# A change to a kernel

A Trainium2 kernel in raw Bass. Each change is traced through the code before it is run; then its result is given, and at the end why.

## The inputs

From the reference program:

~~~python
D_MODEL = 2048
BATCH = 1
SEQ = 256
DEPTH = 1
CONV_CH = 1024
CONV_K = 31
N_HEADS = 8
QK_NOPE = 128
QK_ROPE = 64
V_HEAD = 128
QK_HEAD = QK_NOPE + QK_ROPE
Q_LORA = 768
KV_LORA = 512
ATTN_CH = N_HEADS * V_HEAD
MIX_WIDTH = CONV_CH + ATTN_CH
IN_COLS = 2 * CONV_CH + Q_LORA + KV_LORA + QK_ROPE
ROPE_THETA = 10000.0
Q_BLOCK = 128
D_FF = ((8 * D_MODEL // 3 + 255) // 256) * 256
EPS = 1e-6
POOL_WIDTH = D_MODEL // 2
POOL_WINDOWS = (2, 4, 8, 16)
POOL_GROUP = POOL_WIDTH // len(POOL_WINDOWS)
LRU_WIDTH = D_MODEL // 2
LRU_HEADS = 8
LRU_HEAD_DIM = LRU_WIDTH // LRU_HEADS
CONV_WIDTH = 4
LRU_C = 8.0
MIX_WIDTH_2 = POOL_WIDTH + LRU_WIDTH
IN_PROJ_WIDTH = POOL_WIDTH + 2 * LRU_WIDTH
PEER_HEADS = 8
PEER_N_KEYS = 128
PEER_N_EXPERTS = PEER_N_KEYS * PEER_N_KEYS
PEER_D_KEY = 256
PEER_HALF = PEER_D_KEY // 2
PEER_TOPK = 16
PEER_CHUNK = 128
_drawn_inputs = setup_inputs
def setup_inputs(seed=0):
    out = dict(first_inputs(seed))
    for name, value in second_inputs(seed + 1).items():
        if name != "x":
            out[name + "_2"] = value
    return out
def setup_inputs(seed=0):
    import zlib
    import numpy as np
    out = dict(_drawn_inputs(seed))
    spreads = {}
    factors = {'conv_ln_b': 3.154,
     'norm1_g_2': 3.928,
     'pool_b_2': 7.617,
     'pool_scale_2': 18.987,
     'conv_b_2': 12.506,
     'gate_a_b_2': 64.0,
     'gate_x_b_2': 50.406,
     'norm2_g_2': 30.272,
     'norm_f_g_2': 7.851}
    for name, (base, spread) in spreads.items():
        noise = np.random.default_rng([zlib.crc32(name.encode()), seed]).standard_normal(out[name].shape)
        drawn = base * np.exp(spread * noise) if base else spread * noise
        out[name] = __import__('jax').numpy.asarray(drawn.astype(out[name].dtype))
    for name, factor in factors.items():
        out[name] = (out[name] * factor).astype(out[name].dtype)
    return out
~~~

## The kernel

This version passes the check below. Parts that the changes do not touch are left out, as marked.

~~~python
from contextlib import ExitStack
import numpy as np
import concourse.bass as bass
from concourse import mybir
ALU = mybir.AluOpType
ACT = mybir.ActivationFunctionType
AX = mybir.AxisListType
F32 = mybir.dt.float32
F32R = mybir.dt.float32r
I32 = mybir.dt.int32
U32 = mybir.dt.uint32
P = 128
S = 256
TT = S // P
D = 2048
DT = D // P
CONV_CH = 1024
CT = CONV_CH // P
CONV_K = 31
HEADS = 8
NOPE, ROPE, VH = 128, 64, 128
QK = NOPE + ROPE
QLT = 768 // P
KVT = 512 // P
# ... lines 25 to 28 left out
SCALE = float(QK) ** -0.5
MASKED = -1e30
POOL_WINDOWS = (2, 4, 8, 16)
WMAX = max(POOL_WINDOWS)
# ... lines 33 to 36 left out
TOPK = 16
# ... lines 38 to 40 left out
HROWS = PH * TOPK
# ... lines 42 to 57 left out
ROW_AT = {what: j for j, what in enumerate(ROW_ORDER)}
# ... lines 59 to 61 left out
    before, uses, count, plan = {}, {}, {}, []
# ... lines 63 to 72 left out
        before[b] = (user, count[user])
    return plan
ROW_PLAN = row_buffers()
RING = 4
UNIT = 2048
KU = 8
CG = 256
# ... lines 80 to 86 stand in the diff
            ("keys", 2, False), ("out2", 16, True)]
    unit, piece, plain, free, loads = {}, {}, {}, [], []
    n_piece = n_plain = 0
    for name, n, split in seq:
        unit[name], piece[name], plain[name] = len(free), n_piece, n_plain
        for _ in range(n):
# ... lines 93 to 95 left out
                free.append((True, n_piece))
            else:
                n_plain += 1
# ... lines 99 to 105 stand in the diff
ADDED = ("post", "postf", "n2")
LATE = ("ffn", "n1", "n2")
SPLITS = {"in1": 0, "out1": 4, "ffn": 8, "in2": 16, "out2": 24}
# ... lines 109 to 116 left out
def param_columns():
    at, col = {}, 0
# ... lines 119 to 123 left out
def build(nc, A, out):
    PC, NPARAM = param_columns()
    n_param_dmas = sum(len(t) for t in PARAM_TILES)
    with ExitStack() as ctx:
        def sem(name):
            return ctx.enter_context(nc.semaphore(name))
        base = -(-nc.sbuf_base // 64) * 64
        place = {}
        at = base
# ... lines 133 to 136 left out
        def sb(name, region, start, shape, dt=F32):
            return nc.alloc_sbuf_tensor_at(name, shape, dt, offset=place[region] + 4 * start)
        raw = sb("raw", "raw", 0, [P, RING, UNIT])
        whi = sb("whi", "whi", 0, [P, 4, KU, P], F32R)
        wlo = sb("wlo", "wlo", 0, [P, 4, KU, P], F32R)
        x_split = sb("x_split", "xhi", 0, [P, DT, 2, S], F32R)
        xhi, xlo = x_split[:, :, 0, :], x_split[:, :, 1, :]
        res = sb("res", "res", 0, [P, DT, S])
        tmp = sb("tmp", "tmp", 0, [P, DT, S])
        mix = sb("mix", "mix", 0, [P, DT, S])
# ... lines 147 to 154 left out
        ident = keep("ident", [P, P])
        ones = keep("ones", [P, P])
        rotT = keep("rotT", [P, P])
# ... lines 158 to 161 left out
        rstd = keep("rstd", [P, S])
        small = keep("small", [P, 64])
        x_stat = keep("x_stat", [P, 6])
        halfpi = keep("halfpi", [P, 1])
# ... lines 166 to 177 left out
        conv_a = sb("conv_a", "arena", 0, [P, CT, S])
        conv_u = sb("conv_u", "arena", 2048, [P, CT, CPAD + S])
        q_lat = sb("q_lat", "arena", 4336, [P, QLT, S])
# ... lines 181 to 193 stand in the diff
        hhi, hlo = h_split[:, :, 0, :], h_split[:, :, 1, :]
        silu = sb("silu", "arena", 2 * HCH * S, [P, 2, S])
        hid = sb("hid", "arena", 2 * HCH * S + 2 * S, [P, 2, S])
        LPAD = LCONV - 1
# ... lines 198 to 222 left out
        sc = [sb(f"sc{t}", "xhi", t * 2 * PH * NKEY, [P, PH, 2, NKEY]) for t in range(TT)]
# ... lines 224 to 233 left out
        pl_all = ctx.enter_context(nc.psum_tensor("pl", [P, 2048], F32))
        pg_all = ctx.enter_context(nc.psum_tensor("pg", [P, 2048], F32))
        pl = [pl_all[:, n * 512:(n + 1) * 512] for n in range(4)]
        pg = [pg_all[:, n * 512:(n + 1) * 512] for n in range(4)]
# ... lines 238 to 244 left out
        pos_in = sem("pos_in")
        slot_full = [sem(f"slot_full{n}") for n in range(RING)]
# ... lines 247 to 251 left out
        plain_used = sem("plain_used")
        x_hi = sem("x_hi")
        x_lo = sem("x_lo")
        const_ready = sem("const_ready")
        par_T = sem("par_T")
        par_ready = sem("par_ready")
# ... lines 258 to 267 left out
        norm_sum = sem("norm_sum")
        norm_inv = sem("norm_inv")
        norm_rstd = sem("norm_rstd")
        norm_out = sem("norm_out")
        in1_ready = sem("in1_ready")
        u_ready = sem("u_ready")
        conv_step = sem("conv_step")
        mean_sum = sem("mean_sum")
        centred = sem("centred")
        conv_silu = sem("conv_silu")
        q_ready = sem("q_ready")
        kv_ready = sem("kv_ready")
        freq_done = sem("freq_done")
        trig_arg = sem("trig_arg")
        trig_ready = sem("trig_ready")
# ... lines 283 to 288 stand in the diff
        exp_ready = sem("exp_ready")
        prob_ready = sem("prob_ready")
        pT_done = sem("pT_done")
        pT_ready = sem("pT_ready")
        o_done = sem("o_done")
        o_ready = sem("o_ready")
# ... lines 295 to 367 left out
        def landed(unit):
            return 16 * LOADS[unit]
        def sq_count(n, t4):
            return sum(8 if m in WIDE else -(-k // 4) for m, k in NORMS[:n]) + t4 + 1
        def tiles_before(n):
            return sum(k for m, k in NORMS[:n] if m not in LATE)
        def two_tiles(a, g, i=None):
            return a[:, 2 * g:2 * g + 2, :] if i is None else a[:, bass.ds(i * 4 + 2 * g, 2), :]
        def col(name, t=0, n=1):
            return par[:, PC[name] + t:PC[name] + t + n]
        def conv_tap(k, c):
            return col("conv_w_lo", k * CT + c) if k < 16 else col("conv_w_hi", (k - 16) * CT + c)
        def plain(unit, *shape):
            n = int(np.prod(shape))
            v = raw[:, unit % RING, 0:n]
# ... lines 383 to 389 stand in the diff
            return UNIT0[name] + 2 * (g - first)
        block = ctx.enter_context(nc.Block())
        @block.sync
        def _(sp):
            for t in range(TT):
                sp.dma_start(xin[:, t, :], A["x"][0, t * P:(t + 1) * P, :]).then_inc(x_in[t], 16)
            def slot_free(unit, i=None, step=0):
                if unit < RING:
                    return
                split, count = FREE[unit - RING]
                s = w_lo if split else plain_used
                if i is None:
                    sp.wait_ge(s, count)
                else:
                    sp.wait_ge(s, i * step + (count - step))
            def split_unit(unit, src, k=KU):
                dst = raw[:, unit % RING, 0:k * CG].rearrange("p (k c) -> p k c", k=k)
                sp.dma_start(dst, src).then_inc(slot_full[unit % RING], 16)
            def block_of(w, k0, k, cols, c=CG):
                return w[0, k0 * P:(k0 + k) * P, cols:cols + c].rearrange("(k p) c -> p k c", p=P)
# ... lines 410 to 426 left out
            for t, tile in enumerate(PARAM_TILES):
                r = 0
                for name, rows in tile:
                    if name == "conv_w_lo":
                        src = A["conv_w"][0, 0:16, :]
                    elif name == "conv_w_hi":
                        src = A["conv_w"][0, 16:CONV_K, :]
                    else:
                        src = A[name][0]
                        if len(src.shape) == 1:
                            src = src.rearrange("(a n) -> a n", a=1)
                    flat = src.rearrange("a n -> (a n)").rearrange("(r c) -> r c", c=P)
                    sp.dma_start(prow[r:r + rows, t, :], flat).then_inc(par_in, 16)
# ... lines 440 to 442 left out
            sp.dma_start(angle[:].bitcast(I32), A["positions"].broadcast_to([P, S])).then_inc(pos_in, 16)
            for n in range(2, len(IN1_COLS)):
                group(UNIT0["in1"] + 2 * n, A["w_in"], IN1_COLS[n])
            u = UNIT0["kraw"]
            slot_free(u)
            c = 2 * CONV_CH + (QLT + KVT) * P
# ... lines 449 to 454 stand in the diff
                w = plain(u, QLT // 2, 2 * QK)
                for a in range(2):
# ... lines 457 to 467 stand in the diff
                groups(UNIT0[f"down{j}"], 4, [(A["w_down"], a * CG, 2 * CG, t0, n // 2) for a in range(2)])
            for m in range(4):
                u = UNIT0["in2a"] + m
                slot_free(u)
# ... lines 472 to 474 left out
            for n, w in enumerate(("gate_a_w_2", "gate_x_w_2")):
                u = UNIT0["gates"] + n
                slot_free(u)
                sp.dma_start(plain(u, 8, P), A[w][0].rearrange("h p c -> p h c")).then_inc(slot_full[u % RING], 16)
            for n in range(8, 12):
                if n == 11:
                    u = UNIT0["pool"]
                    slot_free(u)
                    sp.dma_start(plain(u, 4, 2, 2 * P), A["pool_w_2"][0].rearrange("g (k p) c -> p g k c", p=P))\
                        .then_inc(slot_full[u % RING], 16)
                group(in2_unit(n), A["w_in_2"], IN2_COLS[n])
            for n, w in enumerate(("peer_keys1_2", "peer_keys2_2")):
                u = UNIT0["keys"] + n
                slot_free(u)
                sp.dma_start(plain(u, PH, P), A[w][0].rearrange("h p c -> p h c")).then_inc(slot_full[u % RING], 16)
            groups(UNIT0["out2"], 4, [(A["w_out_2"], j * CG, 2 * CG, 0, KU) for j in range(2)])
            sp.wait_ge(lru_y, 8)
            sp.dma_start(gain_d[:], A["norm2_g_2"].broadcast_to([P, D])).then_inc(zgain_in, 16)
# ... lines 493 to 512 left out
            def link(ins):
                steps[0] += 1
                ins.then_inc(const_step, 1)
                pool.wait_ge(const_step, steps[0])
# ... lines 517 to 579 left out
        def _(pe):
# ... lines 581 to 605 left out
            def norm_total(n, sq):
                tiles = NORMS[n][1]
                if n:
                    pe.wait_ge(norm_inv, n)
                for t in range(tiles):
                    if t % 4 == 0:
                        pe.wait_ge(norm_sq, sq_count(n, t // 4))
                    last = mm(pnorm, ones[:], sq[:, t, :], start=(t == 0), stop=(t == tiles - 1))
                last.then_inc(norm_sum, 1)
# ... lines 615 to 659 left out
            def two_groups(piece, arriving, name, apart=True):
# ... lines 661 to 677 left out
                for q in range(4):
                    n = piece + q
                    pe.wait_ge(w_lo, n + 1)
                    for x in range(KU):
                        last = mm(pl[q][:, 0:S], wlo[:, n % 4, x, :], x_split[:, x, 0, :], start=False, stop=False,
                                  skip_group_check=True)
# ... lines 684 to 693 left out
            pe.wait_ge(par_ready, 1)
            pe.wait_ge(xn_ready, 8)
            for j in range(2):
                pe.wait_ge(in1_ready, j + 1)
                group(PIECE0["in1"] + 4 * j, PAIRS[j], arriving="in1", apart=False)
# ... lines 699 to 704 stand in the diff
            pe.wait_ge(slot_full[u % RING], landed(u))
            pe.wait_ge(in1_ready, 14)
            for t in range(DT):
# ... lines 708 to 741 stand in the diff
                for a in range(2):
                    for t in range(KVT):
                        mm(pl[n][:, a * S:(a + 1) * S], w[:, t, a, 0:NOPE], kv_lat[:, t, :], start=(t == 0), stop=(t == KVT - 1))
                if n == 2:
                    pe.wait_ge(kv_ready, 4)
                for tt in range(TT):
                    for t in range(KVT):
# ... lines 749 to 793 stand in the diff
            wide_total("post")
            pairs = 0
            for c, (t0, n) in enumerate(CHUNKS):
# ... lines 797 to 956 left out
        def _(act):
            activation = nc.scalar.activation
            def copy(o, i):
                return nc.scalar.activation(o, i, ACT.Copy)
            def four(bank):
                return bank[:].rearrange("p (a b) -> p a b", a=4)
            def two(bank):
                return bank[:].rearrange("p (a b) -> p a b", a=2)
            def norm_squares(n, src, sq):
                tiles = NORMS[n][1]
                for t in range(0, tiles, 4):
                    e = min(t + 4, tiles)
                    activation(sq[:, t:e, :], src[:, t:e, :], ACT.Square).then_inc(norm_sq, 1)
            def norm_root(n):
                act.wait_ge(norm_inv, n + 1)
                if n:
                    act.wait_ge(norm_out, tiles_before(n))
                activation(rstd[:], invms[:], ACT.Sqrt).then_inc(norm_rstd, 1)
            def weights_hi(unit, piece, k=KU, i=None, step=0, halves=(0, 1), after=None, parts=(0, 1)):
                for half in halves:
                    u = unit + half
                    act.wait_ge(slot_full[u % RING], landed(u) if i is None else i * (2 * step) + landed(u))
                    w = raw[:, u % RING, 0:k * CG].rearrange("p (k f c) -> p k f c", k=k, f=2)
                    for f in parts:
                        n = piece + 2 * half + f
                        if after:
                            act.wait_ge(hi_used, after)
                        elif n >= 4:
                            act.wait_ge(piece_used, n - 3 if i is None else i * step + (n - 3))
                        copy(whi[:, n % 4, 0:k, :], w[:, :, f, :]).then_inc(w_hi, 1)
# ... lines 987 to 1001 left out
            for t in range(TT):
                act.wait_ge(x_in[t], 16)
                activation(xsq[:, t, :], xin[:, t, :], ACT.Square, accum_out=x_stat[:, t:t + 1]).then_inc(x_sq, 1)
                for f4 in range(4):
                    n = 4 * t + f4
                    act.wait_ge(x_T, n + 1)
                    copy(res[:, f4 * 4:f4 * 4 + 4, t * P:(t + 1) * P], four(pg[n % 3])).then_inc(res_ready, 1)
# ... lines 1009 to 1012 left out
            copy(par[:], pl[0][:, 0:NPARAM]).then_inc(par_ready, 1)
            weights_hi(UNIT0["in1"], PIECE0["in1"], halves=(0,))
            for t in range(0, DT, 4):
                act.wait_ge(xn_ready, 4 + t // 4 + 1)
                copy(xhi[:, t:t + 4, :], mix[:, t:t + 4, :]).then_inc(x_hi, 1)
            weights_hi(UNIT0["in1"], PIECE0["in1"], halves=(1,))
            def in1_out(g):
                act.wait_ge(piece_used, PIECE0["in1"] + 4 * (g + 1))
                a, b = PAIRS[g % 2]
                if g < 8:
                    j = g // 2
                    if g % 2 == 0:
                        dst, fn = conv_a[:, 2 * j:2 * j + 2, :], ACT.Copy
                    else:
                        dst, fn = sig[:, j % 2], ACT.Sigmoid
                        if j >= 2:
# ... lines 1029 to 1035 stand in the diff
            for g in range(1, len(IN1_COLS)):
                weights_hi(UNIT0["in1"] + 2 * g, PIECE0["in1"] + 4 * g)
                in1_out(g - 1)
# ... lines 1039 to 1079 stand in the diff
            def exponentials(hd):
                b = hd % 2 * 512
                act.wait_ge(s_max, hd + 1)
                if hd >= 2:
                    act.wait_ge(pT_done, hd - 1)
                m = 40 + hd % 2 * 4
                activation(prob[:, b:b + P], score[:, b:b + P], ACT.Exp, bias=small[:, m:m + 1],
# ... lines 1087 to 1117 stand in the diff
                copy(xhi[:, t:t + 4, :], mix[:, t:t + 4, :]).then_inc(x_hi, 1)
            def gains(a, name, norm, g, i=None):
                done = sq_count(NI[norm], g)
                act.wait_ge(norm_sq, done if i is None else i * 2 + done)
                for f in range(2):
                    t = 2 * g + f
                    if i is None:
                        d, gain = a[:, t, :], col(name, t)
                    else:
                        d = a[:, bass.ds(i * 4 + t, 1), :].rearrange("p a b -> p (a b)")
                        gain = par[:, bass.ds(i * 4 + (PC[name] + t), 1)]
                    last = activation(d, d, ACT.Copy, scale=gain)
                last.then_inc(gained, 1)
            def layer(name, turns, copied, ready, src, sq, next_weights):
                u, n = UNIT0[name], PIECE0[name]
                def out(g, i=None):
                    done = n + 6 if g == 0 and i is None else n + 4 * (g + 1)
                    act.wait_ge(piece_used, done if i is None else i * 8 + done)
                    copy(two_tiles(src, g, i), parts(g % 2)[0]).then_inc(copied, 1)
                    act.wait_ge(ready, 3 + g if i is None else i * 2 + (3 + g))
                    activation(two_tiles(sq, g, i), two_tiles(src, g, i), ACT.Square).then_inc(norm_sq, 1)
# ... lines 1139 to 1342 left out
        def _(dve):
            V = nc.vector
            steps = [0]
            def link(ins):
                steps[0] += 1
                ins.then_inc(dve_step, 1)
                dve.wait_ge(dve_step, steps[0])
            def norm_inverse(n, d):
                dve.wait_ge(norm_sum, n + 1)
                link(V.tensor_scalar(meansq[:], pnorm, 1.0 / d, EPS, ALU.mult, ALU.add))
                if n:
                    dve.wait_ge(norm_rstd, n)
                V.reciprocal(invms[:], meansq[:]).then_inc(norm_inv, 1)
# ... lines 1356 to 1358 left out
            def norm_finish(n, src, gain, dst, d):
                norm_scale(n, d)
                for t in range(NORMS[n][1]):
                    V.scalar_tensor_tensor(dst[:, t, :], src[:, t, :], col(gain, t), rstd[:], ALU.mult, ALU.mult)\
                        .then_inc(norm_out, 1)
            def weights_lo(unit, piece, k=KU, i=None, step=0, between=None, halves=(0, 1), early=False, parts=(0, 1)):
                for half in halves:
                    u = unit + half
                    w = raw[:, u % RING, 0:k * CG].rearrange("p (k f c) -> p k f c", k=k, f=2)
                    for f in parts:
                        n = piece + 2 * half + f
                        dve.wait_ge(w_hi, n + 1 if i is None else i * step + (n + 1))
                        if early:
                            dve.wait_ge(piece_used, n - 3)
                        V.tensor_tensor(wlo[:, n % 4, 0:k, :], w[:, :, f, :], whi[:, n % 4, 0:k, :].bitcast(F32), ALU.subtract)\
                            .then_inc(w_lo, 1)
                        if between:
                            between()
# ... lines 1377 to 1398 left out
            dve.wait_ge(par_ready, 1)
            dve.wait_ge(x_T, 8)
            dve.wait_ge(x_norm, TT)
            for n in range(8):
                t, f4 = n // 4, n % 4
                dve.wait_ge(xn_T, n + 1)
                V.tensor_tensor(mix[:, f4 * 4:f4 * 4 + 4, t * P:(t + 1) * P], pl[1 + n % 3][:].rearrange("p (a b) -> p a b", a=4),
                                col("pre_mix_norm", f4 * 4, 4).unsqueeze(2).broadcast_to([P, 4, P]), ALU.mult).then_inc(xn_ready, 1)
# ... lines 1407 to 1410 left out
            taps = []
            n_taps = [0]
            def add_taps(n):
                for k, c in taps[n_taps[0]:n_taps[0] + n]:
                    u = conv_u[:, c, k:k + S]
                    if k == 0:
                        ins = V.tensor_scalar(conv_a[:, c, :], u, conv_tap(0, c), col("conv_b", c), ALU.mult, ALU.add)
                    else:
                        dve.wait_ge(conv_step, n_taps[0] - 1)
# ... lines 1420 to 1427 stand in the diff
                    V.tensor_tensor(conv_u[:, 2 * j:2 * j + 2, CPAD:], conv_a[:, 2 * j:2 * j + 2, :], sig[:, j % 2], ALU.mult)\
# ... lines 1429 to 1469 stand in the diff
                m = 40 + hd % 2 * 4
# ... lines 1471 to 1479 stand in the diff
            def normalise(hd):
                b = hd % 2 * 512
                m = 42 + hd % 2 * 4
                r = 52 + hd % 2 * 2
                dve.wait_ge(exp_ready, 2 * hd + 2)
                link(V.reciprocal(small[:, r:r + 2], small[:, m:m + 2]))
# ... lines 1486 to 1510 stand in the diff
            def layer(name, turns, copied, ready, dst):
                u, n = UNIT0[name], PIECE0[name]
                def out(g, i=None):
# ... lines 1514 to 1527 left out
            def residual(n, ready, next_gain, name, unit, piece, turn):
                dve.wait_ge(gained, 8 * turn)
                norm_scale(n, D)
                for k in range(9):
                    if k < 8:
                        f = slice(2 * k, 2 * k + 2)
                        V.tensor_tensor(tmp[:, f, :], tmp[:, f, :], rstd[:].unsqueeze(1).broadcast_to([P, 2, S]), ALU.mult)\
                            .then_inc(norm_out, 2)
# ... lines 1536 to 1912 left out
~~~

## The check

Each version is built for the chip and then run in the instruction-level simulator with its race detector on. The run must end, and the outputs must be finite and agree with the reference within bounds. A version can fail by a data race, a semaphore race, a deadlock, NaN or inf, wrong values, a read of memory that it has not written, or a refusal by the build. The simulator fills memory that was never written with NaN and refuses most reads of bytes that still belong to an earlier tile. The race detector takes semaphore waits and drains, with what follows from them, as order. Queue order serves between TensorE's matmuls and transposes, except in the row-tile case below; on another engine it does not order a compute instruction's write after an earlier compute instruction's read, whatever the distance. It also counts as data races, when nothing orders them, two engines on one PSUM bank and 32-partition quadrant, reads included; two matmuls from different row tiles of one tiling mode into one bank and quadrant; and two Pool instructions in which different Q7 cores both read or both write the same 16 partitions, the cores being counted from each operand's start partition. A wait on an engine's compute instruction covers its earlier compute instructions. Most reads of SBUF or PSUM bytes last written under another tensor's name are refused, padding included.

## Change 1, to the kernel above

~~~diff
--- before.py
+++ after.py
@@ -80,7 +80,7 @@
 HCH = 16
 CHUNKS = [(c, min(HCH, FT - c)) for c in range(0, FT, HCH)]
 def unit_plan():
-    seq = [("in1", 26, True), ("kraw", 1, False), ("uq", HEADS, False), ("ukv", HEADS // 2, False), ("out1", 16, True)]
+    seq = [("in1", 26, True), ("kraw", 1, False), ("ukv", HEADS // 2, False), ("uq", HEADS, False), ("out1", 16, True)]
     for j, (_, n) in enumerate(CHUNKS):
         seq += [(f"gu{j}", 2 * n, True), (f"down{j}", 16, True)]
     seq += [("in2a", 16, True), ("gates", 2, False), ("in2b", 6, True), ("pool", 1, False), ("in2c", 2, True),
@@ -99,7 +99,7 @@
                 free.append((False, n_plain))
     return unit, piece, plain, free, loads
 UNIT0, PIECE0, PLAIN0, FREE, LOADS = unit_plan()
-NORMS = (("q", QLT), ("kv", KVT), ("ln", CT), ("conv", CT), ("attn", 8), ("post", 16),
+NORMS = (("kv", KVT), ("q", QLT), ("ln", CT), ("conv", CT), ("attn", 8), ("post", 16),
          ("ffn", 16), ("postf", 16), ("n1", 16), ("n2", 16))
 NI = {name: n for n, (name, _) in enumerate(NORMS)}
 WIDE = ("post", "ffn", "postf", "n1", "n2")
@@ -181,13 +181,15 @@
         kv_lat = sb("kv_lat", "arena", 5872, [P, KVT, S])
         k_raw = sb("k_raw", "arena", 6896, [P, S])
         sig = sb("sig", "arena", 7152, [P, 2, 2, S])
+        sq_ln = sb("sq_ln", "arena", 2048, [P, CT, S])
+        rot = sb("rot", "arena", 7152, [P, HEADS // 2, S])
         mean_b = sb("mean_b", "arena", 8176, [P, S])
         angle = sb("angle", "arena", 8432, [P, S])
         cosT = sb("cosT", "arena", 8688, [P, S])
         sinT = sb("sinT", "arena", 8944, [P, S])
         k_pe = sb("k_pe", "arena", 9200, [P, S])
-        q_nope = sb("q_nope", "xhi", 0, [P, HEADS, S])
-        q_pe = sb("q_pe", "xhi", 2048, [P, HEADS // 2, S])
+        q_nope = sb("q_nope", "wlo", 2048, [P, HEADS, S])
+        q_pe = sb("q_pe", "whi", 3072, [P, HEADS // 2, S])
         k_nope = sb("k_nope", "xlo", 0, [P, HEADS, S])
         v_tok = sb("v_tok", "xlo", 2048, [P, TT, HEADS * VH])
         h_split = sb("h_split", "arena", 0, [P, HCH, 2, S], F32R)
@@ -283,6 +285,7 @@
         rot_done = sem("rot_done")
         rot_read = sem("rot_read")
         roped = sem("roped")
+        rot_step = sem("rot_step")
         s_done = sem("s_done")
         s_ready = sem("s_ready")
         s_max = sem("s_max")
@@ -383,7 +386,7 @@
             if len(shape) == 2:
                 return v.rearrange("p (a b) -> p a b", a=shape[0])
             return v.rearrange("p (a b c) -> p a b c", a=shape[0], b=shape[1])
-        IN1_COLS = [c for j in range(4) for c in (j * CG, CONV_CH + j * CG)] + [2 * CONV_CH + j * CG for j in range(5)]
+        IN1_COLS = [c for j in range(4) for c in (j * CG, CONV_CH + j * CG)] + [2 * CONV_CH + j * CG for j in (3, 4, 0, 1, 2)]
         IN2_COLS = [CONV_CH + j * CG for j in range(4)] + [j * CG for j in range(4)] + [2 * CONV_CH + j * CG for j in range(4)]
         def in2_unit(g):
             name, first = ("in2a", 0) if g < 8 else ("in2b", 8) if g < 11 else ("in2c", 11)
@@ -449,6 +452,11 @@
             for a in range(2):
                 sp.dma_start(plain(u, DT, 2, ROPE)[:, :, a, :], block_of(A["w_in"], 0, DT, c, ROPE))\
                     .then_inc(slot_full[u % RING], 16)
+            for n in range(HEADS // 2):
+                u = UNIT0["ukv"] + n
+                c = 2 * (NOPE + VH)
+                slot_free(u)
+                sp.dma_start(plain(u, KVT, c), block_of(A["w_ukv"], 0, KVT, n * c, c)).then_inc(slot_full[u % RING], 16)
             for m in range(HEADS):
                 u, n, half = UNIT0["uq"] + m, m // 2, m % 2
                 slot_free(u)
@@ -457,11 +465,6 @@
                     for at, c, m in ((a * NOPE, 0, NOPE), (2 * NOPE + a * ROPE, NOPE, ROPE)):
                         src = block_of(A["w_uq"], half * QLT // 2, QLT // 2, (2 * n + a) * QK + c, m)
                         sp.dma_start(w[:, :, at:at + m], src).then_inc(slot_full[u % RING], 16)
-            for n in range(HEADS // 2):
-                u = UNIT0["ukv"] + n
-                c = 2 * (NOPE + VH)
-                slot_free(u)
-                sp.dma_start(plain(u, KVT, c), block_of(A["w_ukv"], 0, KVT, n * c, c)).then_inc(slot_full[u % RING], 16)
             groups(UNIT0["out1"], 4, [(A["w_out"], j * CG, 2 * CG, 0, KU) for j in range(2)], True)
             for j, (t0, n) in enumerate(CHUNKS):
                 groups(UNIT0[f"gu{j}"], n // 2, [(A[w], t0 * P, CG, 0, KU) for w in ("w_gate", "w_up")], j == 0)
@@ -699,6 +702,7 @@
             pe.wait_ge(const_ready, 4)
             mm(pg[0][:, 0:1], freq_row[0:1, :], ones[0:1, 0:1], start=True, stop=True).then_inc(freq_done, 1)
             layer(PIECE0["in1"], 6, in1_ready, first=1, apart=False)
+            norm_total(NI["kv"], tmp[:, 6:10, :])
             pe.wait_ge(in1_ready, 13)
             group(PIECE0["in1"] + 48, PAIRS[0], apart=False)
             u = UNIT0["kraw"]
@@ -708,34 +712,7 @@
                 last = mm(pl[2][:, 0:S], plain(u, DT, 2 * ROPE)[:, t, :], mix[:, t, :], start=(t == 0), stop=(t == DT - 1))
             last.then_inc(plain_used, 1)
             norm_total(NI["q"], tmp)
-            norm_total(NI["kv"], tmp[:, 6:10, :])
-            pe.wait_ge(norm_out, tiles_before(NI["q"] + 1))
-            pe.wait_ge(in1_ready, 16)
-            for n in range(HEADS // 2):
-                if n >= 2:
-                    pe.wait_ge(q_ready, 2 * (n - 1))
-                for half in range(2):
-                    u = UNIT0["uq"] + 2 * n + half
-                    pe.wait_ge(slot_full[u % RING], landed(u))
-                    w = plain(u, QLT // 2, 2 * QK)
-                    for t in range(QLT // 2):
-                        k = half * QLT // 2 + t
-                        for a in range(2):
-                            mm(pl[2 * (n % 2) + a][:, 0:S], w[:, t, a * NOPE:(a + 1) * NOPE], q_lat[:, k, :],
-                               start=(k == 0), stop=(k == QLT - 1))
-                        last = mm(pg[n % 2][:, 0:S], w[:, t, 2 * NOPE:], q_lat[:, k, :], start=(k == 0), stop=(k == QLT - 1))
-                    last.then_inc(plain_used, 1)
-            pe.wait_ge(q_ready, HEADS)
-            for n in range(2):
-                mm(pl[n][:], rotT[:], q_pe[:, 2 * n:2 * n + 2, :], start=True, stop=True)
-            mm(pg[0][:, 0:S], rotT[:], k_raw[:], start=True, stop=True).then_inc(rot_done, 1)
-            pe.wait_ge(conv_step, CONV_K * CT)
-            for t in range(CT):
-                last = mm(pg[2][:, 0:S], ones[:], conv_a[:, t, :], start=(t == 0), stop=(t == CT - 1))
-            last.then_inc(mean_sum, 1)
-            pe.wait_ge(norm_out, tiles_before(NI["kv"] + 1))
-            pe.wait_ge(rot_read, 1)
-            for n in range(HEADS // 2):
+            def keys_values(n):
                 u = UNIT0["ukv"] + n
                 pe.wait_ge(slot_full[u % RING], landed(u))
                 w = plain(u, KVT, 2, NOPE + VH)
@@ -749,45 +726,99 @@
                         last = mm(pg[tt][:, n % 2 * S:(n % 2 + 1) * S], kv_lat[:, t, tt * P:(tt + 1) * P],
                                   w[:, t, :, NOPE:NOPE + VH], start=(t == 0), stop=(t == KVT - 1))
                 last.then_inc(plain_used, 1)
-                if n == 1:
-                    norm_total(NI["ln"], tmp[:, 0:8, :])
-            pe.wait_ge(roped, 1)
+            def head_queries(n, half):
+                u = UNIT0["uq"] + 2 * n + half
+                pe.wait_ge(slot_full[u % RING], landed(u))
+                w = plain(u, QLT // 2, 2 * QK)
+                if half == 0 and n >= 2:
+                    pe.wait_ge(q_ready, 2 * (n - 1))
+                for a in range(3):
+                    if a == 2 and half == 0 and n:
+                        pe.wait_ge(q_ready, 2 * n - 1)
+                    for t in range(QLT // 2):
+                        k = half * QLT // 2 + t
+                        bank = pg[0][:, 0:S] if a == 2 else pl[n % 2][:, a * S:(a + 1) * S]
+                        last = mm(bank, w[:, t, a * NOPE:(a + 1) * NOPE], q_lat[:, k, :], start=(k == 0), stop=(k == QLT - 1),
+                                  skip_group_check=True)
+                last.then_inc(plain_used, 1)
+            def rotate(n):
+                pe.wait_ge(q_ready, 2 * n + 1)
+                pe.wait_ge(rot_read, n + 1)
+                mm(pg[0][:, S:2 * S], rotT[:], q_pe[:, n, :], start=True, stop=True, skip_group_check=True).then_inc(rot_done, 1)
+            pe.wait_ge(norm_out, tiles_before(NI["kv"] + 1))
+            pe.wait_ge(in1_ready, 15)
+            keys_values(0)
+            pe.wait_ge(in1_ready, 16)
+            mm(pg[2][:, S:2 * S], rotT[:], k_raw[:], start=True, stop=True).then_inc(rot_done, 1)
+            keys_values(1)
+            keys_values(2)
+            keys_values(3)
+            pe.wait_ge(conv_step, CONV_K * CT)
+            for t in range(CT):
+                last = mm(pg[2][:, 0:S], ones[:], conv_a[:, t, :], start=(t == 0), stop=(t == CT - 1))
+            last.then_inc(mean_sum, 1)
+            pe.wait_ge(norm_out, tiles_before(NI["q"] + 1))
             pe.wait_ge(kv_ready, 8)
+            head_queries(0, 0)
+            head_queries(0, 1)
+            head_queries(1, 0)
+            head_queries(1, 1)
+            rotate(0)
+            norm_total(NI["ln"], sq_ln)
             def scores(hd):
                 if hd >= 2:
                     pe.wait_ge(s_ready, hd - 1)
+                pe.wait_ge(roped, hd // 2 + 2)
+                pe.wait_ge(q_ready, hd // 2 * 2 + 2)
                 for qt, at, n in ((0, 0, P), (1, P, S)):
                     q = slice(qt * P, (qt + 1) * P)
-                    mm(pl[hd % 2][:, at:at + n], q_nope[:, hd, q], k_nope[:, hd, 0:n], start=True, stop=False)
+                    mm(pl[2 + hd % 2][:, at:at + n], q_nope[:, hd, q], k_nope[:, hd, 0:n], start=True, stop=False)
                     r = slice(hd % 2 * ROPE, (hd % 2 + 1) * ROPE)
-                    last = mm(pl[hd % 2][:, at:at + n], q_pe[r, hd // 2, q], k_pe[r, 0:n], start=False, stop=True)
+                    last = mm(pl[2 + hd % 2][:, at:at + n], q_pe[r, hd // 2, q], k_pe[r, 0:n], start=False, stop=True)
                 last.then_inc(s_done, 1)
             prob = tmp[:, 8:12, :].rearrange("p a b -> p (a b)")
             probT = tmp[:, 12:16, :].rearrange("p a b -> p (a b)")
-            scores(0)
-            scores(1)
-            for hd in range(HEADS):
+            def transposes(hd):
                 b = hd % 2 * 512
                 pe.wait_ge(prob_ready, hd + 1)
                 if hd >= 2:
                     pe.wait_ge(pT_ready, hd - 1)
                 for n in range(3):
-                    last = nc.tensor.transpose(pl[2 + hd % 2][:, n * P:(n + 1) * P], prob[:, b + n * P:b + (n + 1) * P], ident[:])
+                    last = nc.tensor.transpose(pg[1 + hd % 2][:, n * P:(n + 1) * P], prob[:, b + n * P:b + (n + 1) * P], ident[:])
                 last.then_inc(pT_done, 1)
-                if hd + 2 < HEADS:
-                    scores(hd + 2)
+            def values(hd):
+                b = hd % 2 * 512
                 pe.wait_ge(pT_ready, hd + 1)
-                if hd >= 2:
-                    pe.wait_ge(o_ready, hd - 1)
+                if hd >= 1:
+                    pe.wait_ge(o_ready, hd)
                 v = slice(hd * VH, (hd + 1) * VH)
-                mm(pg[1 + hd % 2][:, 0:S], v_tok[:, 0, v], probT[:, b:b + S], start=True, stop=False, skip_group_check=True)
-                mm(pg[1 + hd % 2][:, P:S], v_tok[:, 1, v], probT[:, b + S:b + S + P], start=False, stop=True,
+                mm(pg[3][:, S:2 * S], v_tok[:, 0, v], probT[:, b:b + S], start=True, stop=False, skip_group_check=True)
+                mm(pg[3][:, S + P:2 * S], v_tok[:, 1, v], probT[:, b + S:b + S + P], start=False, stop=True,
                    skip_group_check=True).then_inc(o_done, 1)
-                if hd == 1:
-                    norm_total(NI["conv"], conv_a)
-            half_group(PIECE0["out1"], 0, PAIRS[0], arriving="out1")
+            def pair(n, between):
+                scores(2 * n)
+                scores(2 * n + 1)
+                between()
+                transposes(2 * n)
+                transposes(2 * n + 1)
+                if n == 2:
+                    rotate(3)
+                values(2 * n)
+                values(2 * n + 1)
+            def between_0():
+                head_queries(2, 0)
+                head_queries(2, 1)
+                rotate(1)
+            def between_1():
+                norm_total(NI["conv"], conv_a)
+                head_queries(3, 0)
+                rotate(2)
+            pair(0, between_0)
+            pair(1, between_1)
+            pair(2, lambda: head_queries(3, 1))
+            pair(3, lambda: half_group(PIECE0["out1"], 0, PAIRS[0], arriving="out1"))
+            half_group(PIECE0["out1"] + 2, 0, PAIRS[1])
             norm_total(NI["attn"], tmp)
-            half_group(PIECE0["out1"] + 2, 0, PAIRS[1])
             half_group(PIECE0["out1"] + 4, 1, PAIRS[0], arriving="out1")
             half_group(PIECE0["out1"] + 6, 1, PAIRS[1])
             layer(PIECE0["out1"], 4, out1_ready, first=1)
@@ -1029,7 +1060,7 @@
                             act.wait_ge(u_ready, j - 1)
                 else:
                     j = g - 8
-                    dst, fn = (q_lat[:, 2 * j:2 * j + 2, :] if j < 3 else kv_lat[:, 2 * j - 6:2 * j - 4, :]), ACT.Copy
+                    dst, fn = (kv_lat[:, 2 * j:2 * j + 2, :] if j < 2 else q_lat[:, 2 * j - 4:2 * j - 2, :]), ACT.Copy
                 activation(dst[:, 0, :], a[:, 0:S], fn)
                 activation(dst[:, 1, :], b[:, 0:S], fn).then_inc(in1_ready, 1)
             PAIRS = (pl[0:2], pl[2:4])
@@ -1039,41 +1070,36 @@
                 if g == 2:
                     act.wait_ge(freq_done, 1)
                     copy(small[:, 32:33], pg[0][:, 0:1]).then_inc(par_ready, 1)
+                if g == 10:
+                    act.wait_ge(in1_ready, 12)
+                    norm_squares(NI["kv"], kv_lat, tmp[:, 6:10, :])
+                if g == 11:
+                    act.wait_ge(const_ready, 7)
+                    act.wait_ge(trig_arg, 2)
+                    activation(sinT[:], sinT[:], ACT.Sin).then_inc(trig_ready, 1)
+                    activation(cosT[:], cosT[:], ACT.Sin, bias=halfpi[:], scale=-1.0).then_inc(trig_ready, 1)
+            norm_root(NI["kv"])
             in1_out(len(IN1_COLS) - 1)
             act.wait_ge(in1_ready, 15)
             norm_squares(NI["q"], q_lat, tmp)
-            norm_squares(NI["kv"], kv_lat, tmp[:, 6:10, :])
             act.wait_ge(plain_used, PLAIN0["kraw"] + 1)
             copy(k_raw[:], pl[2][:, 0:S]).then_inc(in1_ready, 1)
             norm_root(NI["q"])
-            norm_root(NI["kv"])
-            act.wait_ge(const_ready, 7)
-            act.wait_ge(trig_arg, 2)
-            activation(sinT[:], sinT[:], ACT.Sin).then_inc(trig_ready, 1)
-            activation(cosT[:], cosT[:], ACT.Sin, bias=halfpi[:], scale=-1.0).then_inc(trig_ready, 1)
             for n in range(HEADS // 2):
-                act.wait_ge(plain_used, PLAIN0["uq"] + 2 * n + 2)
-                for a in range(2):
-                    last = copy(q_nope[:, 2 * n + a, :], pl[2 * (n % 2) + a][:, 0:S])
-                last.then_inc(q_ready, 1)
-                copy(q_pe[:, n, :], pg[n % 2][:, 0:S]).then_inc(q_ready, 1)
-            act.wait_ge(centred, CT)
-            act.wait_ge(norm_sum, NI["kv"] + 1)
-            norm_squares(NI["ln"], conv_a, tmp)
-            for n in range(HEADS // 2):
-                if n == 2:
-                    norm_root(NI["ln"])
-                elif n == 3:
-                    act.wait_ge(norm_out, tiles_before(NI["ln"] + 1))
-                    for c in range(CT):
-                        activation(mix[:, c, :], conv_a[:, c, :], ACT.Silu, bias=col("conv_ln_b", c)).then_inc(conv_silu, 1)
-                    act.wait_ge(conv_silu, CT)
-                    norm_squares(NI["conv"], mix, conv_a)
                 act.wait_ge(plain_used, PLAIN0["ukv"] + n + 1)
                 copy(k_nope[:, 2 * n:2 * n + 2, :], two(pl[n])).then_inc(kv_ready, 1)
                 if n % 2:
                     for a in range(2):
                         copy(v_tok[:, a, n // 2 * 512:(n // 2 + 1) * 512], pg[a][:]).then_inc(kv_ready, 1)
+            def queries_out(n):
+                act.wait_ge(plain_used, PLAIN0["uq"] + 2 * n + 2)
+                copy(q_pe[:, n, :], pg[0][:, 0:S]).then_inc(q_ready, 1)
+                copy(q_nope[:, 2 * n:2 * n + 2, :], two(pl[n % 2])).then_inc(q_ready, 1)
+            queries_out(0)
+            act.wait_ge(centred, CT)
+            norm_squares(NI["ln"], conv_a, sq_ln)
+            queries_out(1)
+            norm_root(NI["ln"])
             score = tmp[:, 0:4, :].rearrange("p a b -> p (a b)")
             prob = tmp[:, 8:12, :].rearrange("p a b -> p (a b)")
             probT = tmp[:, 12:16, :].rearrange("p a b -> p (a b)")
@@ -1087,31 +1113,42 @@
                            accum_out=small[:, m + 2:m + 3]).then_inc(exp_ready, 1)
                 activation(prob[:, b + P:b + 3 * P], score[:, b + P:b + 3 * P], ACT.Exp, bias=small[:, m + 1:m + 2],
                            accum_out=small[:, m + 3:m + 4]).then_inc(exp_ready, 1)
-            def outputs(hd):
-                act.wait_ge(o_done, hd + 1)
-                copy(mix[:, 8 + hd, :], pg[1 + hd % 2][:, 0:S]).then_inc(o_ready, 1)
-            exponentials(0)
-            for hd in range(HEADS):
-                if hd + 1 < HEADS:
-                    exponentials(hd + 1)
+            def prob_out(hd):
                 act.wait_ge(pT_done, hd + 1)
                 if hd >= 2:
                     act.wait_ge(o_done, hd - 1)
-                copy(probT[:, hd % 2 * 512:hd % 2 * 512 + 3 * P], pl[2 + hd % 2][:, 0:3 * P]).then_inc(pT_ready, 1)
-                if hd:
-                    outputs(hd - 1)
-                if hd == 1:
+                copy(probT[:, hd % 2 * 512:hd % 2 * 512 + 3 * P], pg[1 + hd % 2][:, 0:3 * P]).then_inc(pT_ready, 1)
+            def outputs(hd):
+                act.wait_ge(o_done, hd + 1)
+                copy(mix[:, 8 + hd, :], pg[3][:, S:2 * S]).then_inc(o_ready, 1)
+            for n in range(HEADS // 2):
+                exponentials(2 * n)
+                exponentials(2 * n + 1)
+                if n == 0:
+                    act.wait_ge(norm_out, tiles_before(NI["ln"] + 1))
+                    for c in range(CT):
+                        activation(mix[:, c, :], conv_a[:, c, :], ACT.Silu, bias=col("conv_ln_b", c)).then_inc(conv_silu, 1)
+                    queries_out(2)
+                elif n == 1:
                     norm_root(NI["conv"])
-                if hd == HEADS - 2:
+                elif n == 2:
+                    queries_out(3)
+                elif n == 3:
+                    act.wait_ge(norm_out, tiles_before(NI["conv"] + 1))
+                    for t in range(0, 8, 4):
+                        copy(xhi[:, t:t + 4, :], mix[:, t:t + 4, :]).then_inc(x_hi, 1)
+                prob_out(2 * n)
+                prob_out(2 * n + 1)
+                outputs(2 * n)
+                if n == 0:
+                    act.wait_ge(conv_silu, CT)
+                    norm_squares(NI["conv"], mix, conv_a)
+                outputs(2 * n + 1)
+                if n == 2:
                     weights_hi(UNIT0["out1"], PIECE0["out1"], halves=(0,))
-            act.wait_ge(s_max, HEADS)
-            act.wait_ge(norm_out, tiles_before(NI["conv"] + 1))
-            for t in range(0, 8, 4):
-                copy(xhi[:, t:t + 4, :], mix[:, t:t + 4, :]).then_inc(x_hi, 1)
-            outputs(HEADS - 1)
+            weights_hi(UNIT0["out1"], PIECE0["out1"], halves=(1,))
             act.wait_ge(o_ready, HEADS)
             norm_squares(NI["attn"], mix[:, 8:16, :], tmp)
-            weights_hi(UNIT0["out1"], PIECE0["out1"], halves=(1,))
             norm_root(NI["attn"])
             for t in range(8, DT, 4):
                 act.wait_ge(norm_out, tiles_before(NI["attn"]) + t - 4)
@@ -1420,8 +1457,22 @@
                         ins = V.scalar_tensor_tensor(conv_a[:, c, :], u, conv_tap(k, c), conv_a[:, c, :], ALU.mult, ALU.add)
                     ins.then_inc(conv_step, 1)
                     n_taps[0] += 1
+            def trig():
+                dve.wait_ge(pos_in, 16)
+                dve.wait_ge(par_ready, 2)
+                link(V.tensor_copy(c_, a_.bitcast(I32)))
+                link(V.tensor_scalar(a_, c_, small[:, 32:33], None, ALU.mult))
+                link(V.tensor_scalar(s_, a_, 1.0 / TURN, None, ALU.mult))
+                link(V.tensor_scalar(s_, s_, MAGIC, None, ALU.add))
+                link(V.tensor_scalar(s_, s_, MAGIC, None, ALU.subtract))
+                for part in (T1, T2, T3):
+                    link(V.scalar_tensor_tensor(a_, s_, -part, a_, ALU.mult, ALU.add))
+                V.tensor_scalar(s_, a_, 3.1415925, -3.1415925, ALU.min, ALU.max).then_inc(trig_arg, 1)
+                V.scalar_tensor_tensor(c_, a_, -1.0, a_, ALU.mult, ALU.max).then_inc(trig_arg, 1)
             for g in range(1, len(IN1_COLS)):
-                weights_lo(UNIT0["in1"] + 2 * g, PIECE0["in1"] + 4 * g, between=lambda: add_taps(4))
+                weights_lo(UNIT0["in1"] + 2 * g, PIECE0["in1"] + 4 * g, between=lambda: add_taps(4 if g < 9 else 3))
+                if g == 9:
+                    trig()
                 if g % 2 == 0 and g <= 8:
                     j = g // 2 - 1
                     dve.wait_ge(in1_ready, 2 + g)
@@ -1429,41 +1480,30 @@
                         .then_inc(u_ready, 1)
                     dve.wait_ge(u_ready, j + 1)
                     taps += [(k, c) for k in range(CONV_K) for c in (2 * j, 2 * j + 1)]
-            dve.wait_ge(pos_in, 16)
-            dve.wait_ge(par_ready, 2)
-            link(V.tensor_copy(c_, a_.bitcast(I32)))
-            link(V.tensor_scalar(a_, c_, small[:, 32:33], None, ALU.mult))
-            link(V.tensor_scalar(s_, a_, 1.0 / TURN, None, ALU.mult))
-            link(V.tensor_scalar(s_, s_, MAGIC, None, ALU.add))
-            link(V.tensor_scalar(s_, s_, MAGIC, None, ALU.subtract))
-            for part in (T1, T2, T3):
-                link(V.scalar_tensor_tensor(a_, s_, -part, a_, ALU.mult, ALU.add))
-            V.tensor_scalar(s_, a_, 3.1415925, -3.1415925, ALU.min, ALU.max).then_inc(trig_arg, 1)
-            V.scalar_tensor_tensor(c_, a_, -1.0, a_, ALU.mult, ALU.max).then_inc(trig_arg, 1)
+            norm_finish(NI["kv"], kv_lat, "kv_norm", kv_lat, KVT * P)
+            add_taps(24)
             norm_finish(NI["q"], q_lat, "q_norm", q_lat, QLT * P)
-            norm_finish(NI["kv"], kv_lat, "kv_norm", kv_lat, KVT * P)
             add_taps(len(taps))
             dve.wait_ge(trig_ready, 2)
             dve.wait_ge(rot_done, 1)
-            rot = tmp[:, 8:8 + HEADS // 2, :]
-            for n in range(2):
-                V.tensor_tensor(rot[:, 2 * n:2 * n + 2, :], pl[n][:].rearrange("p (a b) -> p a b", a=2),
-                                s_.unsqueeze(1).broadcast_to([P, 2, S]), ALU.mult)
-            V.tensor_tensor(k_pe[:], pg[0][:, 0:S], s_, ALU.mult).then_inc(rot_read, 1)
+            V.tensor_tensor(k_pe[:], pg[2][:, S:2 * S], s_, ALU.mult).then_inc(rot_read, 1)
+            V.tensor_tensor(k_raw[:], k_raw[:], c_, ALU.mult).then_inc(rot_step, 1)
+            dve.wait_ge(rot_read, 1)
+            dve.wait_ge(rot_step, 1)
+            V.tensor_tensor(k_pe[:], k_pe[:], k_raw[:], ALU.add).then_inc(roped, 1)
             dve.wait_ge(mean_sum, 1)
             link(V.tensor_scalar(mean_b[:], pg[2][:, 0:S], 1.0 / CONV_CH, None, ALU.mult))
             for c in range(CT):
                 V.tensor_tensor(conv_a[:, c, :], conv_a[:, c, :], mean_b[:], ALU.subtract).then_inc(centred, 1)
-            dve.wait_ge(rot_read, 1)
-            V.tensor_tensor(q_pe[:], q_pe[:], c_.unsqueeze(1).broadcast_to([P, HEADS // 2, S]), ALU.mult)
-            link(V.tensor_tensor(k_raw[:], k_raw[:], c_, ALU.mult))
-            V.tensor_tensor(q_pe[:], q_pe[:], rot, ALU.add)
-            V.tensor_tensor(k_pe[:], k_pe[:], k_raw[:], ALU.add).then_inc(roped, 1)
-            dve.wait_ge(centred, CT)
-            norm_finish(NI["ln"], conv_a, "conv_ln_g", conv_a, CONV_CH)
+            def rope(n):
+                dve.wait_ge(rot_done, n + 2)
+                V.tensor_tensor(rot[:, n, :], pg[0][:, S:2 * S], s_, ALU.mult).then_inc(rot_read, 1)
+                V.tensor_tensor(q_pe[:, n, :], q_pe[:, n, :], c_, ALU.mult).then_inc(rot_step, 1)
+                dve.wait_ge(rot_read, n + 2)
+                dve.wait_ge(rot_step, n + 2)
+                V.tensor_tensor(q_pe[:, n, :], q_pe[:, n, :], rot[:, n, :], ALU.add).then_inc(roped, 1)
             score = tmp[:, 0:4, :].rearrange("p a b -> p (a b)")
             prob = tmp[:, 8:12, :].rearrange("p a b -> p (a b)")
-            dve.wait_ge(roped, 1)
             dve.wait_ge(const_ready, 7)
             def head_scores(hd):
                 b = hd % 2 * 512
@@ -1471,9 +1511,11 @@
                 dve.wait_ge(s_done, hd + 1)
                 if hd >= 2:
                     dve.wait_ge(exp_ready, 2 * (hd - 1))
-                V.scalar_tensor_tensor(score[:, b:b + 3 * P], pl[hd % 2][:, 0:3 * P], SCALE,
+                V.scalar_tensor_tensor(score[:, b:b + 3 * P], pl[2 + hd % 2][:, 0:3 * P], SCALE,
                                        mask[:].rearrange("p a b -> p (a b)"), ALU.mult, ALU.add).then_inc(s_ready, 1)
                 dve.wait_ge(s_ready, hd + 1)
+                if hd:
+                    dve.wait_ge(s_max, hd)
                 V.tensor_reduce(small[:, 48:49], score[:, b:b + P], AX.X, ALU.max)
                 link(V.tensor_reduce(small[:, 49:50], score[:, b + P:b + 3 * P], AX.X, ALU.max))
                 V.tensor_scalar(small[:, m:m + 2], small[:, 48:50], -1.0, None, ALU.mult).then_inc(s_max, 1)
@@ -1486,25 +1528,38 @@
                 link(V.tensor_scalar(prob[:, b:b + P], prob[:, b:b + P], small[:, r:r + 1], None, ALU.mult))
                 V.tensor_scalar(prob[:, b + P:b + 3 * P], prob[:, b + P:b + 3 * P], small[:, r + 1:r + 2], None, ALU.mult)\
                     .then_inc(prob_ready, 1)
+            def finish(n, src, gain):
+                dve.wait_ge(norm_rstd, n + 1)
+                for t in range(CT):
+                    V.scalar_tensor_tensor(src[:, t, :], src[:, t, :], col(gain, t), rstd[:], ALU.mult, ALU.mult).then_inc(norm_out, 1)
+            rope(0)
+            dve.wait_ge(centred, CT)
+            norm_inverse(NI["ln"], CONV_CH)
             head_scores(0)
-            dve.wait_ge(s_max, 1)
             head_scores(1)
+            finish(NI["ln"], conv_a, "conv_ln_g")
+            rope(1)
             normalise(0)
-            for hd in range(HEADS):
-                if hd + 1 < HEADS:
-                    normalise(hd + 1)
-                if hd + 2 < HEADS:
-                    dve.wait_ge(s_max, hd + 2)
-                    head_scores(hd + 2)
-                if hd == 1:
-                    norm_inverse(NI["conv"], CONV_CH)
-                elif 2 <= hd < 6:
-                    dve.wait_ge(norm_rstd, NI["conv"] + 1)
-                    for t in range(2 * hd - 4, 2 * hd - 2):
-                        V.scalar_tensor_tensor(mix[:, t, :], mix[:, t, :], col("conv_out_norm", t), rstd[:], ALU.mult, ALU.mult)\
-                            .then_inc(norm_out, 1)
+            normalise(1)
+            head_scores(2)
+            head_scores(3)
+            norm_inverse(NI["conv"], CONV_CH)
+            normalise(2)
+            normalise(3)
+            rope(2)
+            dve.wait_ge(conv_silu, CT)
+            finish(NI["conv"], mix, "conv_out_norm")
+            head_scores(4)
+            head_scores(5)
+            normalise(4)
+            normalise(5)
+            rope(3)
             weights_lo(UNIT0["out1"], PIECE0["out1"], halves=(0,))
+            head_scores(6)
+            head_scores(7)
             input_lo("out1", mix, (0, 4))
+            normalise(6)
+            normalise(7)
             weights_lo(UNIT0["out1"], PIECE0["out1"], halves=(1,))
             norm_finish(NI["attn"], mix[:, 8:16, :], "attn_out_norm", mix[:, 8:16, :], HEADS * VH)
             input_lo("out1", mix, (8, 12))
~~~

### Trace

1. The hunks, in order.
- `unit_plan`: `ukv` is loaded before `uq`, so the plain counts are reordered.
- `NORMS`: kv becomes index 0 and q index 1.
- Buffers: `sq_ln` sits at arena 2048 and `rot` at arena 7152. `q_nope` moves to wlo 2048 and `q_pe` to whi 3072.
- Semaphore `rot_step` is added.
- `IN1_COLS`: the kv columns (3, 4) come before the q columns (0, 1, 2).
- SP: the `ukv` loads are issued first.
- PE: kv total moves early. `keys_values`, `head_queries` and `rotate` are new. Scores go to pl[2..3], transposes to pg[1..2], values to pg[3][:, S:2S], and work is paired by heads.
- ACT: the in1 destinations are swapped, kv squares come at g == 10, trig at g == 11, and `queries_out`, `prob_out` and `outputs` are interleaved.
- DVE: `trig` comes at g == 9, k rope is separated from `rope(n)`, and `finish` and a new head order appear.

2. Do the in1 counts still fit? `dve.wait_ge(in1_ready, 2 + g)` needs `in1_out(g - 1)`, so `in1_out(k)` leaves in1_ready at k + 3. kv is filled by g = 8 and 9, giving 12, and ACT waits for 12 before the kv squares. Group 12 on PAIRS[0] waits 13, kraw on pl[2] waits 14, the last q tiles give 15 and k_raw gives 16. Columns 3 and 4 start at 768 past 2 * CONV_CH, which is kv. These counts agree.

3. Norm counts: kv needs one square instruction (count 1), q two (2, 3), ln two (4, 5) and conv two (6, 7). ACT issues them in that order and PE totals in the order kv, q, ln, conv. The norm_inv waits of 1, 2 and 3 are met in the same order.

4. Are the relocated buffers overwritten too early? A whi or wlo slot is 8 * 128 = 1024 floats. `q_pe` is whi slot 3 and `q_nope` is wlo slots 2 and 3. in1 has 52 pieces, so out1's first half uses slots 0 and 1. Its second half uses 2 and 3, and ACT issues it after `outputs(7)` has waited for o_done 8, behind every score on PE. DVE's second half waits for that w_hi. The first `q_pe` write waits for plain_used from uq, which PE reaches after the last in1 group. `k_nope` starts at xlo 0 and `v_tok` at xlo 2048, past tiles 0 to 7 of `x_split` if xlo follows xhi; the placement lines are left out.

5. k's rotation and the mean share a bank. PE issues `mm(pg[2][:, S:2 * S], rotT[:], k_raw[:], ...).then_inc(rot_done, 1)`. DVE reads it by `V.tensor_tensor(k_pe[:], pg[2][:, S:2 * S], s_, ALU.mult).then_inc(rot_read, 1)`. Does PE wait for that read before it writes pg[2] again?
- After `keys_values(3)` PE has `pe.wait_ge(conv_step, CONV_K * CT)`, which is 31 * 8 = 248, then eight matmuls into `pg[2][:, 0:S]`.
- The DVE order is `add_taps(len(taps))`, trig_ready, rot_done, then the k_pe read. conv_step 248 comes from the last tap, which is before the read. Waiting on it covers only earlier DVE instructions.
- `keys_values` waits for slot_full and, at n = 2, for kv_ready 4. These are DMA and ACT events, and neither follows the k_pe read.
- The first PE wait on rot_read is in `rotate(0)`, after the mean matmuls.

So a DVE read of pg[2] columns 256 to 511 and a PE write of columns 0 to 255 are unordered, on one bank and all four quadrants. The Trainium skill, "PSUM — Partial Sum Buffer", says disjoint columns of one bank × quadrant still collide. The removed block had this rotation in pg[0] and the mean in pg[2]. This is a data race on the printed lines alone.

6. pg[0], queries against rotation. PE runs `head_queries(1, 1)` and then `rotate(0)`, which waits only for q_ready 1 and rot_read 1 and writes `pg[0][:, S:2 * S]`. ACT's `queries_out(1)` reads `pg[0][:, 0:S]` after plain_used PLAIN0["uq"] + 4, and its copy raises q_ready to 3. Nothing in `rotate(0)` waits for 3, so PE's write and ACT's read are unordered on the bank. `rotate(1)` repeats it: it waits for q_ready 3, while the read in `queries_out(2)` raises q_ready to 5. This is a second race.

7. pg[3]. The line defining `pnorm` is left out, so which bank it occupies stays open. ACT issues the conv squares before `outputs(1)`, and `norm_total(NI["conv"], conv_a)` waits only for norm_sq 6 and 7 and norm_inv 3. Should pnorm be in pg[3], that would be one more conflict. The verdict does not use it.

8. Does accumulation survive in `head_queries`? For one head pair pl[n % 2] holds a = 0 in columns 0 to 255 and a = 1 in 256 to 511. Half 0 runs a = 0 with k = 0, 1, 2, then a = 1 with `start=(k == 0)`. That start clears the written bits of the whole 2 KiB bank, as the same PSUM page states. Half 1 then runs a = 0, k = 3 with start false onto clear bits, so it overwrites. The even head's q_nope loses tiles 0 to 2 of its six. `rotate(2)` between `head_queries(3, 0)` and `head_queries(3, 1)` likewise clears the open q_pe group in pg[0]. Both give finite wrong numbers with no error, and `skip_group_check=True` is set on these matmuls.

9. Can the queues lock before that? SP feeds kraw, ukv, then uq, in PE's consumption order. PE's wait for conv_step 248 needs the kv and q norm finishes on DVE, whose totals PE has already issued. `head_queries(1, 0)` waits for q_ready 1 and `queries_out(0)` needs only uq's first two units. `rope(0)` needs rot_done 2, issued before `norm_total(NI["ln"], sq_ln)`. No cycle appears up to the mean matmuls.

10. Are the new scratch areas safe? `sq_ln` covers 2048 floats from arena 2048, inside `conv_u`. ACT writes it after `centred` 8, and therefore after every tap. `rot` reuses `sig`, whose readers come before the taps on DVE, and `rot` is written before it is read. `V.tensor_tensor` with pg[0] or pg[2] has one PSUM input, which is legal.

11. Ranking. The pg[2] conflict is met first, at the mean matmuls, because PE issues them before `rotate(0)` and no chain on any schedule orders the k_pe read with them. The pg[0] conflict follows. The lost partial sums of step 8 would show only in later values and at the output comparison. The forecast is a data race on PSUM banks, with wrong values behind it.

Verdict before the run: it fails with a data race (chance of passing: 2 in 100).

### Result

The version failed with a data race.

~~~text
PsumBankConflict: PSUM bank conflict (core 0): PE WRITE(pg) and the earlier DVE READ(pg) both use PSUM bank 6, partitions 0-31, and nothing orders them: the earlier instruction is DVE instruction #348 and engine PE is only synchronized with DVE instructions through #347.
Prior Instruction I-11605 : DVE TensorTensor wait:S[rot_done]>=1 out=[dt.float32@k_pe_90_set:[[256, 128], [1, 256]]] in=[dt.float32@pg_set+1280:[[2048, 128], [1, 256]], dt.float32@sinT_89_set:[[256, 128], [1, 256]]] op=AluOpType.mult  update:S[rot_read]++1
Current Instruction I-3789 :  PE Matmult wait:S[conv_step]>=248 out=[dt.float32@pg_set+1024:[[2048, 128], [1, 256]]] in=[dt.float32@conv_a_78_set:[[2048, 128], [1, 256]], dt.float32@ones_58_set:[[128, 128], [1, 128]]] start_tensor_calc=True stop_tensor_calc=False tile_size=(128, 128) tile_position=(0, 0) 
~~~

## Trying a fix

Step 5 found this: DVE #348 is the k_pe read of pg[2], raising rot_read, while the mean matmul's conv_step >= 248 covers DVE only through #347. PE needs rot_read 1 first. Steps 6 to 8 name further pg[0], likely pg[3] and start-flag faults, mended too.

~~~diff
--- before.py
+++ after.py
@@ -739,11 +739,11 @@
                         k = half * QLT // 2 + t
                         bank = pg[0][:, 0:S] if a == 2 else pl[n % 2][:, a * S:(a + 1) * S]
-                        last = mm(bank, w[:, t, a * NOPE:(a + 1) * NOPE], q_lat[:, k, :], start=(k == 0), stop=(k == QLT - 1),
+                        last = mm(bank, w[:, t, a * NOPE:(a + 1) * NOPE], q_lat[:, k, :], start=(k == 0 and a != 1), stop=(k == QLT - 1),
                                   skip_group_check=True)
                 last.then_inc(plain_used, 1)
             def rotate(n):
-                pe.wait_ge(q_ready, 2 * n + 1)
+                pe.wait_ge(q_ready, 2 * n + (3 if n < 2 else 1))
                 pe.wait_ge(rot_read, n + 1)
-                mm(pg[0][:, S:2 * S], rotT[:], q_pe[:, n, :], start=True, stop=True, skip_group_check=True).then_inc(rot_done, 1)
+                mm(pg[0][:, S:2 * S], rotT[:], q_pe[:, n, :], start=(n != 2), stop=True, skip_group_check=True).then_inc(rot_done, 1)
             pe.wait_ge(norm_out, tiles_before(NI["kv"] + 1))
             pe.wait_ge(in1_ready, 15)
@@ -755,4 +755,5 @@
             keys_values(3)
             pe.wait_ge(conv_step, CONV_K * CT)
+            pe.wait_ge(rot_read, 1)
             for t in range(CT):
                 last = mm(pg[2][:, 0:S], ones[:], conv_a[:, t, :], start=(t == 0), stop=(t == CT - 1))
@@ -811,4 +812,5 @@
                 rotate(1)
             def between_1():
+                pe.wait_ge(o_ready, 2)
                 norm_total(NI["conv"], conv_a)
                 head_queries(3, 0)
~~~

rot_read 1 orders the mean after the k_pe read. Rotations 0 and 1 wait for q_ready 3 and 5, and o_ready 2 guards the conv total. a = 1 and rotation 2 write onto bits cleared by an earlier start, so open sums survive. Every awaited increment precedes its wait without a cycle. The risk is a further hazard in left-out lines, such as aliases of tmp or the body of half_group. Chance of passing: 77 in 100.

The patched version passed the check.

The pass confirms the missing order. The patch cures the fault, as the mean now follows the `k_pe` read. The change stays whole, but the mean no longer overlaps that read. The edits for steps 6 and 8 passed only together with it, so no run tested one alone. The `o_ready` wait guesses that the left-out `pnorm` is in pg[3]; elsewhere it is needless order. The patched version was not run on a chip.

## Why change 1 failed

The rule comes from the message and the skill page on PSUM: two engines may not touch one bank and 32-partition quadrant unordered, even in different columns. A count reached by an instruction issued before the read does not order the read.

The starting kernel had the rotation in pg[0], the mean in pg[2], and `pe.wait_ge(rot_read, 1)` before pg[0] was reused.

A chip is exposed as well: by the skill page, such an overlap raises `PSUM_COLLISION` and a colliding read mostly returns wrong data. Not run there.

The trace in hindsight. The forecast of the trace was right, and step 5 decided it.

Step 10 is false in "whose readers come before the taps on DVE": the last `sig` reader comes at g == 8, after 96 taps (16 in each of groups 3 to 8). All readers do precede the last tap.

The failing run settles step 5 only. Steps 6 and 8 hold on the code, but no run showed their faults. The patched version has neither: `rotate(0)` and `rotate(1)` wait for q_ready 3 and 5, a = 1 no longer starts, and `rotate(2)` has start false through `start=(n != 2)`.

Step 7 rested on the left-out `pnorm` line and stays open; the patched version keeps the values in pg[3] and puts `pe.wait_ge(o_ready, 2)` before the conv total. Step 4 rested partly on the left-out placement.

To carry over. When a change puts two results in one PSUM bank and 32-partition quadrant, check that every two accesses to them by different engines, reads included, are ordered by waits, directly or through a chain, even when the columns are disjoint. For a write after another engine's read, the chain must start at an increment made by that read or ordered after it. A count reached by an instruction issued before the read does not cover it.
